# A change to a kernel

A Trainium2 kernel in raw Bass for eight cores. Each change is traced through the code before it is run; then its result is given, and at the end why.

## The inputs

From the reference program:

~~~python
D_MODEL = 1024
BATCH = 4
SEQ = 4096
DEPTH = 1
DEC_BATCH = 16
DEC_SEQ = 16
PAST_LEN = 2048
CHUNK = 64
D_MIX = D_MODEL
D_POOL = D_MIX // 2
D_CONV = D_MIX - D_POOL
POOL_WINDOWS = (2, 4, 8, 16)
N_POOL_GROUPS = len(POOL_WINDOWS)
POOL_GROUP = D_POOL // N_POOL_GROUPS
POOL_STATE = max(POOL_WINDOWS) - 1
N_CONV_HEADS = 8
CONV_WIDTH = 3
CONV_STATE = CONV_WIDTH - 1
D_IN = D_POOL + 3 * D_CONV
N_MEM = 256
N_XHEADS = 4
XHEAD_DIM = D_MODEL // N_XHEADS
D_FF = 4 * D_MODEL
EPS = 1e-6
kernel_name = 'hybrid_pool_conv_stream_encoder_step'
def setup_inputs(seed: int = 0) -> dict:
    key = jax.random.key(seed)
    ks = iter(jax.random.split(key, 40))
    def nrm(shape, scale):
        return jax.random.normal(next(ks), shape, jnp.float32) * scale
    def gain(shape):
        return 1.0 + nrm(shape, 0.05)
    L = DEPTH
    return {
        'x_prompt': nrm((BATCH, SEQ, D_MODEL), 1.0),
        'x_sample': nrm((DEC_BATCH, DEC_SEQ, D_MODEL), 1.0),
        'state_pool': nrm((L, DEC_BATCH, POOL_STATE, D_POOL), 1.0),
        'state_conv': nrm((L, DEC_BATCH, CONV_STATE, D_CONV), 1.0),
        'cache_mem_k': nrm((L, DEC_BATCH, N_MEM, N_XHEADS, XHEAD_DIM), 1.0),
        'cache_mem_v': nrm((L, DEC_BATCH, N_MEM, N_XHEADS, XHEAD_DIM), 1.0),
        'mem_prompt': nrm((BATCH, N_MEM, D_MODEL), 1.0),
        'g_mix_pre': gain((L, D_MODEL)),
        'w_in': nrm((L, D_MODEL, D_IN), D_MODEL ** -0.5),
        'w_pool': nrm((L, N_POOL_GROUPS, POOL_GROUP, POOL_GROUP), POOL_GROUP ** -0.5),
        'pool_scale': 0.5 + nrm((L, D_POOL), 0.1),
        'w_conv': nrm((L, CONV_WIDTH, D_CONV), CONV_WIDTH ** -0.5),
        'g_pool_out': gain((L, D_POOL)),
        'g_conv_out': gain((L, D_CONV)),
        'w_out': nrm((L, D_MIX, D_MODEL), D_MIX ** -0.5),
        'g_mix_post': gain((L, D_MODEL)),
        'g_mem': gain((L, D_MODEL)),
        'w_k': nrm((L, D_MODEL, N_XHEADS, XHEAD_DIM), D_MODEL ** -0.5),
        'w_v': nrm((L, D_MODEL, N_XHEADS, XHEAD_DIM), D_MODEL ** -0.5),
        'g_x_pre': gain((L, D_MODEL)),
        'w_q': nrm((L, D_MODEL, N_XHEADS, XHEAD_DIM), D_MODEL ** -0.5),
        'w_co': nrm((L, N_XHEADS, XHEAD_DIM, D_MODEL), D_MODEL ** -0.5),
        'g_x_post': gain((L, D_MODEL)),
        'g_ff_pre': gain((L, D_MODEL)),
        'w_up': nrm((L, D_MODEL, D_FF), D_MODEL ** -0.5),
        'w_down': nrm((L, D_FF, D_MODEL), D_FF ** -0.5),
        'g_ff_post': gain((L, D_MODEL)),
    }
~~~

## The kernel

This version passes the check below. Parts that the changes do not touch are left out, as marked.

~~~python
import numpy as np
import concourse.bass as bass
import concourse.mybir as mybir
from concourse.bass_utils import run_bass_kernel_spmd
F32 = mybir.dt.float32
BF16 = mybir.dt.bfloat16
AF = mybir.ActivationFunctionType
ALU = mybir.AluOpType
_ESZ = {F32: 4, BF16: 2, mybir.dt.int32: 4, mybir.dt.uint8: 1}
def _esz(dt):
    return _ESZ[dt]
def ap_rects(ap):
    t = ap.tensor
    name = t.name
    esz = _esz(ap.dtype)
    a = list(ap.ap)
    off = int(ap.offset)
    space = str(t.space)
    if "DRAM" in space.upper() or "HBM" in space.upper():
        lo = off
        hi = off
        for st, cnt in a:
# ... lines 23 to 32 left out
        c0 = off % rowlen
# ... lines 34 to 39 left out
    c0 = off % rowlen
# ... lines 41 to 71 left out
def _ov(r, q):
    return r[0] < q[1] and q[0] < r[1] and r[2] < q[3] and q[2] < r[3]
def _covers(big, small):
    return big[0] <= small[0] and big[1] >= small[1] and big[2] <= small[2] and big[3] >= small[3]
class Op:
    __slots__ = ("eng", "idx", "fn", "is_dma", "deps", "needs_signal", "sigval",
                 "sem", "semval", "name")
    def __init__(self, eng, fn, is_dma, name):
        self.eng = eng
        self.fn = fn
        self.is_dma = is_dma
        self.deps = {}
        self.needs_signal = False
        self.sigval = None
        self.sem = None
        self.semval = None
        self.name = name
# ... lines 89 to 106 left out
    def __init__(self, rect, writer, readers):
        self.rect = rect
        self.writer = writer
        self.readers = readers
class Prog:
    ENGS = ["pe", "act", "dve", "pool", "sp"]
    def __init__(self, nc, n_dma_sems=None):
        self.nc = nc
        self.ops = {e: [] for e in self.ENGS}
        self.state = {}
        self.n_dma_sems = n_dma_sems or {"sp": 20, "pool": 10, "act": 6}
        self.dma_rr = {e: 0 for e in self.ENGS}
        self.dma_last = {}
    def add(self, eng, fn, reads=(), writes=(), dma=False, name=""):
        op = Op(eng, fn, dma, name)
        op.idx = len(self.ops[eng])
        self.ops[eng].append(op)
        rkey = ("dma", id(op)) if dma else eng
        for ap in reads:
            tn, rects = ap_rects(ap)
            recs = self.state.setdefault(tn, [])
            for rect in rects:
                for rec in recs:
                    if _ov(rec.rect, rect):
                        if rec.writer is not None and rec.writer is not op:
                            op.deps.setdefault(rec.writer, "raw")
                            if op.deps[rec.writer] != "raw":
                                op.deps[rec.writer] = "raw"
                        rec.readers = [q for q in rec.readers if q[0] != rkey or not _covers(rect, q[1])]
                        rec.readers.append((rkey, rect, op))
        for ap in writes:
            tn, rects = ap_rects(ap)
            recs = self.state.setdefault(tn, [])
            for rect in rects:
                keep = []
                for rec in recs:
                    if _ov(rec.rect, rect):
                        if rec.writer is not None and rec.writer is not op:
                            op.deps.setdefault(rec.writer, "war")
                        for _, rr, rd in rec.readers:
                            if rd is not op and _ov(rr, rect):
                                op.deps.setdefault(rd, "war")
                        for piece in _minus(rec.rect, rect):
                            keep.append(Rec(piece, rec.writer, [q for q in rec.readers if _ov(q[1], piece)]))
                        continue
                    keep.append(rec)
                keep.append(Rec(rect, op, []))
                recs[:] = keep
        if dma:
            n = self.n_dma_sems[eng]
            slot = self.dma_rr[eng] % n
            self.dma_rr[eng] += 1
            prev = self.dma_last.get((eng, slot))
            op.sem = (eng, slot)
            op.semval = 16 if prev is None else prev.semval + 16
            if prev is not None:
                op.deps.setdefault(prev, "war")
            self.dma_last[(eng, slot)] = op
        return op
    def emit(self, final_wait_eng="sp"):
# ... lines 167 to 191 left out
        for e in ("pe", "act", "dve", "pool"):
            esem[e] = stack.enter_context(nc.semaphore("s_" + e))
        dsem = {}
        for e, n in self.n_dma_sems.items():
            for s in range(n):
                if (e, s) in self.dma_last:
                    dsem[(e, s)] = stack.enter_context(nc.semaphore("d_%s_%d" % (e, s)))
        def run(e, eng):
            seen = {}
            for op in self.ops[e]:
# ... lines 202 to 214 left out
                for kk, (k, v) in waits.items():
                    eng.wait_ge(k, v)
                    seen[kk] = v
                ins = op.fn(eng)
                if op.is_dma:
                    ins.then_inc(dsem[op.sem], 16)
                elif op.needs_signal:
                    ins.then_inc(esem[e], 1)
            if e == final_wait_eng:
# ... lines 224 to 227 left out
        with nc.Block() as block:
            @block.tensor
            def _(eng):
                run("pe", eng)
            @block.scalar
            def _(eng):
                run("act", eng)
            @block.vector
            def _(eng):
                run("dve", eng)
            @block.gpsimd
            def _(eng):
                run("pool", eng)
            @block.sync
            def _(eng):
                run("sp", eng)
        stack.close()
    def stats(self):
        return {e: len(self.ops[e]) for e in self.ENGS}
NCORES = 8
D = 1024
TP = 2048
EPS = 1e-6
RING = 6
XH = 16
NB = 8
XW = 16 + NB * 128 + 32
MW = NB * 128 + 32
UW = 16 + NB * 128 + 64
VW = 2 + NB * 128 + 36
U_TILES = [[(0, 272), (272, 528), (528, 784), (784, 1072)], [(16, 528), (528, 1040)]]
A_TILES = [[(14, 368), (368, 720), (720, 1072)], [(16, 528), (528, 1040)]]
P_TILES = [[(0, 528), (528, 1072)], [(16, 528), (528, 1040)]]
P_AT = [(12, 16), (4, 8)]
MAP_AT = [[[(1, 5), (1, 7), (1, 9), (1, 11)], [(2, 1), (2, 3), (2, 5), (2, 7)], [(2, 9), (2, 11), (3, 1), (3, 3)]],
          [[(1, 4), (1, 5), (1, 6), (1, 7)], [(2, 2), (2, 3), (2, 4), (2, 5)]]]
F_TILES = [[(16, 368), (368, 720), (720, 1072)], [(16, 528), (528, 1040)]]
Q_TILES = [F_TILES[0], [(16, 400), (400, 784), (784, 1040)]]
SMP = "s"
def _blocks():
    out = []
    for g in range(2):
        out += [("w_in", 0, 0), ("w_in", 0, 2), ("w_in", 0, 3), ("w_in", 0, 1), ("w_out", 0, 0), ("w_out", 0, 1)]
        out += [("w_q", 0, 0), ("w_q", 0, 1)]
        if g == 0:
            out += [("w_k", 0, 0), ("w_k", 0, 1), ("w_v", 0, 0), ("w_v", 0, 1)]
            out += [("w_co", 0, 0), ("w_co", 0, 1)]
        else:
            out += [("vw", 0, 0), ("vw", 0, 1)]
        out += [("w_up", 0, c) for c in range(8)]
        out += [("w_down", q, h) for h in range(2) for q in range(4)]
    return out
def build_program():
    nc = bass.Bass("TRN2", target_bir_lowering=False)
    P = Prog(nc, n_dma_sems={"sp": 24, "pool": 12, "act": 2})
    def din(name, shape, dt=F32):
        return nc.dram_tensor(name, list(shape), dt, kind="ExternalInput")
    def dout(name, shape, dt=F32):
        return nc.dram_tensor(name, list(shape), dt, kind="ExternalOutput")
# ... lines 287 to 301 left out
    kvsc = nc.dram_tensor("kvsc", [128, 2048], BF16, kind="Internal")
    vwsc = nc.dram_tensor("vwsc", [2, 128, 4096], BF16, kind="Internal")
    def sb(name, shape, dt=F32):
        return nc.alloc_sbuf_tensor(name, list(shape), dt)
    X = sb("X", [128, (NB + 1) * D])
    stg = sb("stg", [128, 2 * D])
    xT = sb("xT", [128, 8 * XW], BF16)
    mg = sb("mg", [128, 9216], BF16)
    un = sb("un", [128, 16896])
    ring = [sb("ring%d" % i, [128, 4096], BF16) for i in range(RING)]
    gp = sb("gp", [128, D])
    xsb = sb("xsb", [128, 2 * D], BF16)
    idf = sb("idf", [128, 128]); idb = sb("idb", [128, 128], BF16)
    ones = sb("ones", [128, 128], BF16); bd64 = sb("bd64", [128, 128], BF16)
    epsb = sb("epsb", [128, 1])
    gcs = sb("gcs", [128, 32]); pvt = sb("pvt", [128, 24]); psg = sb("psg", [128, 4])
# ... lines 318 to 320 left out
    psel = sb("psel", [128, 544])
    hu = sb("hu", [128, 64]); hv = sb("hv", [128, 8])
    psum = nc.alloc_psum_tensor("psum", [128, 4096], F32)
# ... lines 324 to 326 left out
    stgb = stg.bitcast(BF16)
    xsbf = xsb.bitcast(F32)
    def uf(off, n):
        return un[:, off // 4: off // 4 + n]
    def ub(off, n):
        return unb[:, off // 2: off // 2 + n]
# ... lines 333 to 336 left out
    def pick(ids):
        i = min(ids, key=lambda k: lru[k])
        lru_n[0] += 1
        lru[i] = lru_n[0]
        return i
    def bank():
        i = pick(bset[0])
        return psum[:, i * 512:(i + 1) * 512]
    def tbank():
        i = pick(tset[0])
        return psum[:, i * 512:(i + 1) * 512], psumb[:, i * 1024:(i + 1) * 1024]
    def pair():
        i = min((0, 2, 4), key=lambda k: max(lru[k], lru[k + 1]))
        lru_n[0] += 1
        lru[i] = lru[i + 1] = lru_n[0]
        return psum[:, i * 512:(i + 2) * 512]
    def mm(out, lhsT, rhs, start, stop):
        P.add("pe", lambda e: e.matmul(out, lhsT=lhsT, rhs=rhs, start=start, stop=stop),
              reads=[lhsT, rhs], writes=[out])
    def tr(out, in_, idn):
        P.add("pe", lambda e: e.transpose(out=out, in_=in_, identity=idn), reads=[in_, idn], writes=[out])
    def act(out, in_, func, scale=1.0, bias=None, accum=None):
        rd = [in_]
        wr = [out]
        kw = {}
        if bias is not None:
            kw["bias"] = bias
            rd.append(bias)
        if not isinstance(scale, float):
            rd.append(scale)
        if accum is not None:
            kw["accum_out"] = accum
            wr.append(accum)
        P.add("act", lambda e: e.activation(out=out, in_=in_, func=func, scale=scale, **kw), reads=rd, writes=wr)
    def tt(out, in0, in1, op):
        P.add("dve", lambda e: e.tensor_tensor(out=out, in0=in0, in1=in1, op=op), reads=[in0, in1], writes=[out])
    def ts(out, in0, s1, op0):
        rd = [in0] + ([] if isinstance(s1, float) else [s1])
        P.add("dve", lambda e: e.tensor_scalar(out=out, in0=in0, scalar1=s1, scalar2=None, op0=op0),
              reads=rd, writes=[out])
    def stt(out, in0, scalar, in1, op0, op1):
        rd = [in0, in1] + ([] if isinstance(scalar, float) else [scalar])
        P.add("dve", lambda e: e.scalar_tensor_tensor(out=out, in0=in0, scalar=scalar, in1=in1, op0=op0, op1=op1),
              reads=rd, writes=[out])
    def vcopy(out, in_):
        P.add("dve", lambda e: e.tensor_copy(out=out, in_=in_), reads=[in_], writes=[out])
    def vrecip(out, in_):
        P.add("dve", lambda e: e.reciprocal(out=out, in_=in_), reads=[in_], writes=[out])
    def vnegmax(out, in_):
        P.add("dve", lambda e: e.tensor_reduce(out=out, in_=in_, axis=mybir.AxisListType.X, op=ALU.max, negate=True),
              reads=[in_], writes=[out])
    def vmemset(ap, v):
        P.add("dve", lambda e: e.memset(ap, v), writes=[ap])
    def dma(q, out, in_, rd=True, wr=True):
        P.add(q, lambda e: e.dma_start(out=out, in_=in_), reads=[in_] if rd else [], writes=[out] if wr else [],
              dma=True)
    now = [0]
    inside = [False]
    order = [0]
    due = []
    def later(n, fn):
        order[0] += 1
        due.append((now[0] + n + (0 if inside[0] else 1), order[0], fn))
    def tick():
        now[0] += 1
        inside[0] = True
        while True:
            ready = [d for d in due if d[0] <= now[0]]
            if not ready:
                break
            d = min(ready, key=lambda r: r[0:2])
            due.remove(d)
            d[2]()
        inside[0] = False
    def drain():
        while due:
            tick()
    seq = _blocks()
    class Stream:
        def __init__(self):
            self.issued = 0
            self.pos = 0
            self.avail = list(range(RING))
            self.slot_of = {}
            self.held = []
        def view(self, i):
            return ring[self.slot_of[i]][:, :].rearrange("p (kc n) -> p kc n", kc=8)
        def load_first(self):
            wn, r, c = seq[0]
            self.slot_of[0] = self.avail.pop(0)
            dst = self.view(0)
            for k in range(2):
                src = wd[wn][r * 1024 + k * 512:r * 1024 + (k + 1) * 512, c * 512:(c + 1) * 512].rearrange(
                    "(kc p) n -> p kc n", p=128)
                d = dst[:, k * 4:(k + 1) * 4, :]
                P.add("pool", lambda e, src=src, d=d: e.dma_start(out=d, in_=src), reads=[halo] if k == 0 else [],
                      writes=[d], dma=True)
            self.issued = 1
            return dst[:, 0:4, :]
        def load(self, after=None):
            while self.issued < len(seq) and self.avail:
                wn, r, c = seq[self.issued]
                self.slot_of[self.issued] = self.avail.pop(0)
                if wn == "vw":
                    dma("pool", ring[self.slot_of[self.issued]][:, :], vwsc[c])
                    self.issued += 1
                    continue
                src = wd[wn][r * 1024:(r + 1) * 1024, c * 512:(c + 1) * 512].rearrange("(kc p) n -> p kc n", p=128)
                dst = self.view(self.issued)
                P.add("pool", lambda e, src=src, dst=dst: e.dma_start(out=dst, in_=src),
                      reads=[] if after is None else [after], writes=[dst], dma=True)
                self.issued += 1
        def next(self):
            i = self.pos
            self.pos += 1
            self.held.append(i)
            return self.view(i)
        def keep(self, k=0):
            return self.slot_of[self.held.pop(k)]
        def give(self, slot):
            self.avail.append(slot)
            self.load()
        def free(self, k=0):
            i = self.held.pop(k)
            self.avail.append(self.slot_of[i])
            self.load()
    stream = Stream()
    def rows(blk):
        return 32 if blk == SMP else 128
    def xcol(blk):
        return 16 + NB * 128 if blk == SMP else 16 + 128 * blk
    def Xs(blk):
        k = NB if blk == SMP else blk
        return X[0:rows(blk), k * D:(k + 1) * D]
    def stat(k, j, r):
        return st[0:r, k * 8 + j:k * 8 + j + 1]
    def skey(blk):
        return NB if blk == SMP else blk
    def rstd(ss, t, o, n):
        act(t, ss, AF.Ln, scale=1.0 / n, bias=epsb[0:t.shape[0], 0:1])
        act(o, t, AF.Exp, scale=-0.5)
    xs_rr = [0]
    def pre_a(Xap, r, key, on_act=False, xs=None, junk=None):
        if xs is None:
            k = xs_rr[0] % 2
            xs_rr[0] += 1
            xs = xsb[0:r, k * D:(k + 1) * D]
        act(xs if junk is None else junk, Xap, AF.Square, accum=stat(key, 3, r))
        rstd(stat(key, 3, r), stat(key, 4, r), stat(key, 5, r), D)
        if on_act:
            act(xs, Xap, AF.Copy, scale=stat(key, 5, r))
        else:
            ts(xs, Xap, stat(key, 5, r), ALU.mult)
        return xs
    def turn_rows(xs, r):
        tb = tbank()[1]
        for c in range(8):
            tr(tb[:, c * 128:c * 128 + r], xs[:, c * 128:(c + 1) * 128], idb[0:r, 0:r])
        return tb
    def pre_b(xs, r, gi, dst3):
        gain_out(turn_rows(xs, r), r, gi, dst3)
    def gain_out(tb, r, gi, dst3):
        src = tb.rearrange("p (c t) -> p c t", c=8)[:, :, 0:r]
        gb = gcs[:, gi * 8:(gi + 1) * 8].unsqueeze(2).to_broadcast([128, 8, r])
        tt(dst3, src, gb, ALU.mult)
    xT3 = xT[:, :].rearrange("p (c t) -> p c t", c=8)
    mg3 = mg[:, 0:8 * MW].rearrange("p (c t) -> p c t", c=8)
    def proj(w, jj, lo, hi):
        out = bank()[:, 0:hi - lo]
        for kc in range(8):
            mm(out, w[:, kc, jj * 128:(jj + 1) * 128], xT3[:, kc, lo:hi], kc == 0, kc == 7)
        return out
    WCO = lambda k, cc: pvt[:, 4 + k * 4 + cc: 5 + k * 4 + cc]
    GCO = lambda cc: pvt[:, 20 + cc:21 + cc]
    def load_gp(n):
        dma("sp", gp[:, :], gd[n][0:1, :].broadcast_to([128, D]), rd=False)
    U_OFF = 0
    V_OFF = 4 * UW * 4
    P_OFF = V_OFF + 4 * VW * 4
    S_OFF = P_OFF + 4 * MW * 2
    SW = [592, 528]
    sA_OFF = S_OFF
    sB_OFF = [sA_OFF + 16 * w for w in SW]
    SQ_OFF = [sB_OFF[g] + 12 * SW[g] for g in range(2)]
    RF_OFF = [SQ_OFF[0] + 3072, SQ_OFF[1] + 4096]
# ... lines 522 to 525 left out
    US = lambda g, lo, hi: U3[:, g, 16 + NB * 128:UW].rearrange("p (b c) -> p b c", b=2)[:, :, lo:hi]
    VS = lambda g, lo, hi: V3[:, g, 2 + NB * 128:VW].rearrange("p (b c) -> p b c", b=2)[:, :, lo:hi]
    PEND = 16 + NB * 128
    def b2(ap):
        return ap.rearrange("p (b c) -> p b c", b=2)
    def ev_u(g, ps, lo, hi, on_dve):
        h1 = min(hi, PEND)
        if on_dve:
            vcopy(U3[:, g, lo:h1], ps[:, 0:h1 - lo])
        else:
            act(U3[:, g, lo:h1], ps[:, 0:h1 - lo], AF.Copy)
        if hi > PEND:
            act(US(g, 16, 32), b2(ps[:, PEND - lo:hi - lo]), AF.Copy)
    def ev_C(cc, ps, lo, hi):
        l1 = max(lo, 14)
        h1 = min(hi, PEND)
        act(V3[:, cc, l1 - 14:h1 - 14], ps[:, l1 - lo:h1 - lo], AF.Copy)
        if hi > PEND:
            act(VS(cc, 2, 18), b2(ps[:, PEND - lo:hi - lo]), AF.Copy)
    def ev_h(cc, ps, lo, hi):
        l1 = max(lo, 14)
        h1 = min(hi, PEND)
        v = V3[:, cc, l1 - 14:h1 - 14]
        tt(v, ps[:, l1 - lo:h1 - lo], v, ALU.mult)
        if hi > PEND:
            v = VS(cc, 2, 18)
            tt(v, b2(ps[:, PEND - lo:hi - lo]), v, ALU.mult)
    def pool_ops(grp, lo, hi):
        l1 = max(lo, 16)
        h1 = UW if hi > PEND else hi
        W = h1 - l1 + 16
# ... lines 557 to 559 left out
        p1 = min(hi, PEND)
        n = p1 - l1
        cur = (sA[:, 0, :], sB[:, 0, :], sA[:, 2, :], sB[:, 2, :])
        def fin(g):
            w = 2 << g
            if grp == 0 and lo == 0:
                tt(cur[g][:, 16:32], cur[g][:, 16:32], invcs[:, g * 16:(g + 1) * 16], ALU.mult)
            stt(PL3[:, g, l1 - 16:p1 - 16], cur[g][:, 16:16 + n], 1.0 / w, U3[:, g, l1:p1], ALU.mult, ALU.subtract)
            if hi > PEND:
                cs = b2(cur[g][:, 16 + n:W])[:, :, 16:32]
                stt(b2(PL3[:, g, NB * 128:MW]), cs, 1.0 / w, US(g, 16, 32), ALU.mult, ALU.subtract)
        return [lambda: tt(sA[:, :, 1:W], u[:, :, 1:W], u[:, :, 0:W - 1], ALU.add),
                lambda: fin(0),
                lambda: tt(sB[:, :, 3:W], sA[:, 1:4, 3:W], sA[:, 1:4, 1:W - 2], ALU.add),
                lambda: fin(1),
                lambda: tt(sA[:, 2:4, 7:W], sB[:, 1:3, 7:W], sB[:, 1:3, 3:W - 4], ALU.add),
                lambda: fin(2),
                lambda: tt(sB[:, 2, 15:W], sA[:, 3, 15:W], sA[:, 3, 7:W - 8], ALU.add),
                lambda: fin(3)]
    nrm_rr = [0]
    rf_rr = [0]
    def norm_fin(grp, sq, n, wmat, cnt, src, scal, dst):
        k = nrm_rr[0] % 2
        o2 = tbank()[0][:, 0:n]
        mm(o2, wmat[:, :], sq, True, True)
        if wmat is ones:
            rf = xsbf[:, 512 * (rf_rr[0] % 2):512 * (rf_rr[0] % 2) + n]
            rf_rr[0] += 1
        else:
            rf = uf(RF_OFF[grp] + 2048 * k, n)
            nrm_rr[0] += 1
        act(rf, o2, AF.Ln, scale=1.0 / cnt, bias=epsb[:, 0:1])
        act(rf, rf, AF.Exp, scale=-0.5)
        later(1, lambda: stt(dst, src, scal, rf, ALU.mult, ALU.mult))
    sq_rr = [0]
    map_rr = [0]
    def sq_slot(grp, n, in_map=False):
        if in_map:
            k = map_rr[0] % 4
            map_rr[0] += 1
            return stgb[:, 512 * k:512 * k + n]
        k = sq_rr[0] % 4
        sq_rr[0] += 1
        return mg[:, 8736:8736 + n] if k == 3 and grp == 0 else ub(SQ_OFF[grp] + 1024 * k, n)
    def pool_map(grp, g, lo, hi):
        l1 = max(lo, 16) - 16
        h1 = hi - 16
        n = h1 - l1
        out = bank()[:, 0:n]
        mm(out, wpool[:, g * 128:(g + 1) * 128], PL3[:, g, l1:h1], True, True)
        sq = sq_slot(grp, n, True)
        act(sq, out, AF.Square, scale=pvt[:, g:g + 1])
        later(2 if grp == 0 else 1, lambda: norm_fin(grp, sq, n, ones, 128, out, psg[:, g:g + 1], mg3[:, g, l1:h1]))
    def conv_a(grp, cc):
        act(Z3[:, cc, 0:NB * 128], V3[:, cc, 0:NB * 128], AF.Copy, scale=WCO(0, cc))
        if grp == 0:
            act(b2(Z3[:, cc, NB * 128:MW]), VS(cc, 0, 16), AF.Copy, scale=WCO(0, cc))
    def conv_b(grp, cc, k):
        z = Z3[:, cc, 0:NB * 128]
        stt(z, V3[:, cc, k:k + NB * 128], WCO(k, cc), z, ALU.mult, ALU.add)
        if grp == 0:
            z = b2(Z3[:, cc, NB * 128:MW])
            stt(z, VS(cc, k, k + 16), WCO(k, cc), z, ALU.mult, ALU.add)
    def mix_B(grp, w, cc, lo, hi):
        lo = max(lo, 16)
        n = hi - lo
        ps = proj(w, cc, lo, hi)
        y = Z3[:, cc, lo - 16:hi - 16]
        tt(y, ps, y, ALU.mult)
        sq = sq_slot(grp, n)
        act(sq, y, AF.Square)
        later(3, lambda: norm_fin(grp, sq, n, bd64, 64, y, GCO(cc), mg3[:, 4 + cc, lo - 16:hi - 16]))
    def state_out(grp, src, n, dst):
        ms = stg[0:n, D:D + 512]
        tb = tbank()[0]
        for g in range(4):
            tr(tb[0:n, g * 128:(g + 1) * 128], src(g), idf[:, :])
        vcopy(ms, tb[0:n, :])
        dma("sp", dst, ms, wr=False)
    USs = U3[:, :, 16 + NB * 128:UW].rearrange("p g (b c) -> p g b c", b=2)
    VSs = V3[:, :, 2 + NB * 128:VW].rearrange("p g (b c) -> p g b c", b=2)
    def phase_units(grp, ph):
        nt = len(A_TILES[grp])
        if ph == 0:
            return [(jj, tile) for tile in U_TILES[grp] for jj in range(4)]
        if ph == 1:
            return [(jj, A_TILES[grp][t]) for t in range(nt) for jj in range(4)]
        if ph == 2:
            return [(jj, A_TILES[grp][t]) for jj in range(4) for t in range(nt)]
        if nt == 2:
            return [(jj, A_TILES[grp][t]) for t in range(nt) for jj in range(4)]
        return [(j2 + jj, A_TILES[grp][t]) for j2 in (0, 2) for t in range(nt) for jj in range(2)]
    def stage_A(grp, fill):
        tiles = A_TILES[grp]
        poolq = []
        convq = []
        conv_done = [0] * 4
        maps = {}
        for tm, at in enumerate(MAP_AT[grp]):
            for g in range(4):
                maps[at[g]] = (g, tm)
        def pool_some(n):
            for _ in range(n):
                if poolq:
                    poolq.pop(0)[1]()
        def conv_some():
            if convq:
                cc, k = convq.pop(0)
                conv_b(grp, cc, k)
                conv_done[cc] += 1
        def conv_start(cc):
            conv_a(grp, cc)
            convq.extend([(cc, 1), (cc, 2)])
        n_all = 0
        for ph in range(4):
            w = stream.next()
            units = phase_units(grp, ph)
            for n, (jj, (lo, hi)) in enumerate(units):
# ... lines 678 to 680 left out
                if ph == 0:
                    ev_u(jj, proj(w, jj, lo, hi), lo, hi, grp == 0 and n in (5, 7, 9, 11))
                elif ph == 1:
                    ev_C(jj, proj(w, jj, lo, hi), lo, hi)
                elif ph == 2:
                    ev_h(jj, proj(w, jj, lo, hi), lo, hi)
                    if (lo, hi) == tiles[-1]:
                        later(1, lambda jj=jj: conv_start(jj))
                else:
                    while conv_done[jj] < 2:
# ... lines 691 to 700 left out
                if grp == 1 or ph == 3 or n % 2 == 1 or n > 7:
                    conv_some()
                if ph == 3 and n == 3:
                    if grp == 0:
                        vt = mgf[:, 4352:4368]
                        vcopy(hv[:, :].rearrange("p (g c) -> p g c", g=4), V3[:, :, NB * 128:NB * 128 + 2])
                        vcopy(vt.rearrange("p (g b c) -> p g b c", g=4, b=2), VSs[:, :, :, 16:18])
                        later(3, lambda vt=vt: state_out(grp, lambda g: vt[:, g * 4:(g + 1) * 4], 4, o_conv_s[:, :]))
                    else:
                        later(3, lambda: state_out(grp, lambda g: V3[:, g, NB * 128:NB * 128 + 2], 2, o_conv_p[:, :]))
                n_all += 1
            if ph == 1:
                while poolq:
                    pool_some(1)
                vcopy(hu[:, :].rearrange("p (g c) -> p g c", g=4), U3[:, :, PEND - 16:PEND])
                if grp == 0:
                    ut = mgf[:, 4224:4352]
                    vcopy(ut.rearrange("p (g b c) -> p g b c", g=4, b=2), USs[:, :, :, 16:32])
                    later(3, lambda ut=ut: state_out(grp, lambda g: ut[:, g * 32:(g + 1) * 32], 32, o_pool_s[:, :]))
                else:
                    later(3, lambda: state_out(grp, lambda g: hu[:, g * 16:(g + 1) * 16], 16, o_pool_p[:, :]))
            stream.free()
        assert not convq and not poolq
    o_rr = [0]
    aq = []
    def weave():
        if aq:
            attn_half(*aq.pop(0))
    def from_mg(blk, kc):
        c0 = xcol(blk) - 16
        return mg3[:, kc, c0:c0 + rows(blk)]
    def from_p(blk, kc):
        if blk == SMP:
            return mgs3[:, kc, :]
        return PT3[blk // 4][:, kc, (blk % 4) * 128:(blk % 4 + 1) * 128]
    def out_block(blk, ws, gi, lhs):
        r = rows(blk)
        c0 = xcol(blk) - 16
        ps = pair()[0:r, :]
        key = skey(blk)
        for h in range(2):
            for kc in range(8):
                mm(ps[:, h * 512:(h + 1) * 512], lhs(blk, kc), ws[h][:, kc, :], kc == 0, kc == 7)
            if h == 0:
                weave()
                tick()
        k = o_rr[0] % 2
        o_rr[0] += 1
        O = stg[0:r, k * D:(k + 1) * D]
        junk = stgb[0:r, k * 2 * D:k * 2 * D + D]
        act(junk, ps, AF.Square, accum=stat(key, 0, r))
        rstd(stat(key, 0, r), stat(key, 1, r), stat(key, 2, r), D)
        stt(O, ps, stat(key, 2, r), gp[0:r, :], ALU.mult, ALU.mult)
        xb = Xs(blk)
        P.add("pool", lambda e: e.tensor_tensor(out=xb, in0=xb, in1=O, op=ALU.add), reads=[xb, O], writes=[xb])
        def p2():
            xs = pre_a(xb, r, key, False, None, junk)
            later(4, lambda: pre_b(xs, r, gi, xT3[:, :, c0 + 16:c0 + 16 + r]))
        later(2, p2)
        weave()
        tick()
    Q_OFF = 0
    PT_OFF = 16896
    PB_OFF = PT_OFF + 16384
    KVP_OFF = PB_OFF + 4096
    KVS_OFF = KVP_OFF + 8192
    MT_OFF = 63488
    qT3 = ub(Q_OFF, 8 * MW).rearrange("p (c t) -> p c t", c=8)
    kT_p = ub(KVP_OFF, 2048)
    kvn = [mg[:, 6144:8192], ub(KVP_OFF + 4096, 2048)]
    vT = mg[:, 4096:6144]
    mgs3 = mg[:, 8448:8704].rearrange("p (c t) -> p c t", c=8)
    kT_s = [ub(KVS_OFF + 4096 * b, 2048) for b in range(2)]
    vS_s = [ub(KVS_OFF + 8192 + 4096 * b, 2048) for b in range(2)]
    ckb = [ub(PT_OFF + 4096 * b, 2048) for b in range(2)]
    KVO = [mgf[:, 0:1024], mgf[:, 1024:2048]]
    mT3 = ub(MT_OFF, 2048).rearrange("p (c t) -> p c t", c=8)
    PT3 = [ub(PT_OFF + 8192 * k, 4096).rearrange("p (c t) -> p c t", c=8) for k in range(2)]
    def q_unit(w, half, jj, lo, hi):
        ps = proj(w, jj, lo, hi)
        act(qT3[:, half * 4 + jj, lo - 16:hi - 16], ps, AF.Copy, scale=0.0625)
    p_rr = [0]
    attn_done = set()
    in_co = [0]
    PTS3 = ub(61952, 256).rearrange("p (c t) -> p c t", c=8)
    def attn_half(key, hp):
# ... lines 787 to 801 left out
                   e2 == 0, e2 == 1)
        vnegmax(nm, bk.rearrange("p (h m) -> p h m", h=2))
        k = p_rr[0] % 4
        p_rr[0] += 1
        pb = ub(PB_OFF + 1024 * k, 512)[0:r, :]
        def s2():
            for h in range(2):
                act(pb[:, h * 256:(h + 1) * 256], bk[:, h * 256:(h + 1) * 256], AF.Exp,
                    bias=nm[:, h:h + 1], accum=den[:, h:h + 1])
            def s3():
                vrecip(rd, den)
                for h in range(2):
                    ph = pb[:, h * 256:(h + 1) * 256]
                    ts(ph, ph, rd[:, h:h + 1], ALU.mult)
                def s4():
                    tb = tbank()[1]
                    for c in range(4):
                        tr(tb[:, c * r:(c + 1) * r], pb[:, c * 128:(c + 1) * 128], idb[0:r, 0:r])
                    vcopy(dst, tb[:, 0:4 * r].rearrange("p (c t) -> p c t", c=4))
                    later(1, lambda: attn_done.add((key, hp)))
                later(1 + in_co[0], s4)
            later(1, s3)
        later(1, s2)
    def pv_sample():
        for s in range(2):
            out = bank()[:, 0:128]
            for j in range(8):
                for mc in range(2):
                    mm(out[:, j * 16:(j + 1) * 16], vS_s[s][:, mc * D + j * 128:mc * D + (j + 1) * 128],
                       PTS3[:, (j // 2) * 2 + mc, 16 * s:16 * s + 16], mc == 0, mc == 1)
            vcopy(mgs3[:, :, 16 * s:16 * s + 16], out.rearrange("p (j t) -> p j t", j=8))
    def ck_unit(i):
        b, mc = i // 2, i % 2
        tb = tbank()[1]
        for j in range(8):
            tr(tb[:, j * 128:(j + 1) * 128], ckb[b][:, mc * D + j * 128:mc * D + (j + 1) * 128], idb[:, :])
        vcopy(kT_s[b].rearrange("p (j m) -> p j m", j=8)[:, :, mc * 128:(mc + 1) * 128],
              tb.rearrange("p (j m) -> p j m", j=8))
    def kv_phase(i, after):
        dstT = (kT_p, vT)[i].rearrange("p (j m) -> p j m", j=8)
        nat = kvn[i]
        n = 0
        for half in range(2):
            w = stream.next()
            for mc in range(2):
                out = bank()
                for kc in range(8):
                    mm(out, mT3[:, kc, mc * 128:(mc + 1) * 128], w[:, kc, :], kc == 0, kc == 7)
                c = mc * D + half * 512
                if mc == 0:
                    vo = KVO[i][:, half * 512:(half + 1) * 512]
                    act(vo, out, AF.Copy)
                    vcopy(nat[:, c:c + 512], vo)
                else:
                    act(nat[:, c:c + 512], out, AF.Copy)
                def turn(half=half, mc=mc, c=c):
                    tb = tbank()[1]
                    for jj in range(4):
                        tr(tb[:, jj * 128:(jj + 1) * 128], nat[:, c + jj * 128:c + (jj + 1) * 128], idb[:, :])
                    vcopy(dstT[:, half * 4:half * 4 + 4, mc * 128:(mc + 1) * 128],
                          tb[:, 0:512].rearrange("p (j m) -> p j m", j=4))
                later(2, turn)
                after(n)
                n += 1
# ... lines 866 to 868 left out
    def vw_phase(wco, vw):
        for hd in range(4):
            for mc in range(2):
                c = hd * 2 + mc
                for h in range(2):
                    out = bank()
# ... lines 875 to 888 left out
        in_co[0] = 0
# ... lines 890 to 923 left out
        in_co[0] = 1
# ... lines 925 to 941 left out
    def up_unit(w, c, jj, lo, hi):
        ps = proj(w, jj, lo, hi)
        h = hid3[:, c * 4 + jj, lo - 16:hi - 16]
        act(h, ps, AF.Relu)
        tt(h, h, h, ALU.mult)
    def stage_up(grp):
# ... lines 948 to 950 left out
        order = [(c, t) for c in (0, 1) for t in range(nt - 1)] + [(c, nt - 1) for c in (0, 1)]
# ... lines 952 to 957 left out
        for c in range(2, 8):
# ... lines 959 to 963 left out
            stream.free()
    def obuf(blk):
        k = skey(blk)
        return mgf[0:rows(blk), k * 512:(k + 1) * 512]
    def stage_down(grp, hook):
        bset[0], tset[0] = list(range(7)), [7]
# ... lines 970 to 973 left out
        for h in range(2):
            ws = [stream.next() for _ in range(4)]
            for si, sub in enumerate(subs):
                bks = {b: bank() for b in sub}
                for q in range(4):
                    for b in sub:
                        r = rows(b)
                        c0 = xcol(b) - 16
                        if b == SMP:
                            for kc in range(8):
                                j = kc % 4
                                mm(bks[b][32 * j:32 * j + 32, :], hid3[:, q * 8 + kc, c0:c0 + r], ws[q][:, kc, :],
                                   q == 0 and kc < 4, q == 3 and kc >= 4)
                            if q == 3:
                                act(smx, bks[b], AF.Copy)
                                later(1, lambda h=h: smp_sum(grp, h))
                        else:
                            for kc in range(8):
                                mm(bks[b], hid3[:, q * 8 + kc, c0:c0 + r], ws[q][:, kc, :],
                                   q == 0 and kc == 0, q == 3 and kc == 7)
                            if q == 3:
                                down_evac(grp, h, b, bks[b])
                        hook(h, n)
                        n += 1
                        tick()
                    if si == 1:
                        stream.free()
        bset[0], tset[0] = list(range(6)), [6, 7]
    smx = psel[:, 32:544]
    def smp_sum(grp, h):
        out = bank()[0:32, :]
        mm(out, psel[:, 0:32], smx, True, True)
        down_evac(grp, h, SMP, out)
    def down_evac(grp, h, b, ps):
        r = rows(b)
        key = skey(b)
        if h == 0:
            O = obuf(b)
            act(O, ps, AF.Square, accum=stat(key, 6, r))
            act(stat(key, 6, r), stat(key, 6, r), AF.Identity, scale=1.0 / D, bias=epsb[0:r, 0:1])
            tt(O, ps, gp[0:r, 0:512], ALU.mult)
            return
        k = o_rr[0] % 2
        o_rr[0] += 1
        O = stg[0:r, k * D:k * D + 512]
        act(O, ps, AF.Square, accum=stat(key, 7, r))
        act(stat(key, 1, r), stat(key, 7, r), AF.Ln, scale=1.0 / D, bias=stat(key, 6, r))
        act(stat(key, 2, r), stat(key, 1, r), AF.Exp, scale=-0.5)
        tt(O, ps, gp[0:r, 512:1024], ALU.mult)
        xb = Xs(b)
        def fin():
            stt(xb[:, 0:512], obuf(b), stat(key, 2, r), xb[:, 0:512], ALU.mult, ALU.add)
            r0 = 0 if b == SMP else (grp * NB + b) * 128
            last = grp == 1 and b == NB - 1
            if last:
                dma("act", yp[r0:r0 + 128, 0:512], xb[:, 0:512], wr=False)
            stt(xb[:, 512:1024], O, stat(key, 2, r), xb[:, 512:1024], ALU.mult, ALU.add)
            if b == SMP:
                dma("sp", ysm[:, :], xb, wr=False)
            elif last:
                dma("sp", yp[r0:r0 + 128, 512:1024], xb[:, 512:1024], wr=False)
            else:
                dma("sp", yp[r0:r0 + 128, :], xb, wr=False)
        fin()
    def xrow(grp, b):
        r0 = (grp * NB + b) * 128
        return xp[r0:r0 + 128, :]
    halo = stg[0:16, 0:D]
    memx = [uf(PT_OFF + 8192, 1024), uf(PT_OFF + 12288, 1024)]
    xs_pro = [ub(P_OFF + 2048 * i, 1024) for i in range(4)]
    xs_mem = [ub(KVP_OFF + 2048 * i, 1024) for i in range(2)]
    stT = mgf[0:32, 0:512]
    scT = mgf[0:4, 512:1024]
    dma("sp", halo, xh[:, :], rd=False)
    first = stream.load_first()
    dma("sp", Xs(0), xrow(0, 0), rd=False)
    dma("sp", idf[:, :], ident[:, :], rd=False)
    dma("sp", gcs[:, :], gcol[:, :], rd=False)
    dma("sp", Xs(1), xrow(0, 1), rd=False)
    P.add("sp", lambda e: e.dma_start(out=Xs(2), in_=xrow(0, 2)), reads=[first], writes=[Xs(2)], dma=True)
    for b in (3, 4):
        dma("sp", Xs(b), xrow(0, b), rd=False)
# ... lines 1056 to 1059 left out
    dma("sp", Xs(SMP), xsm[:, :], rd=False)
    P.add("pool", lambda e: e.dma_start(out=wpool[:, :].rearrange("p (g d) -> p g d", g=4),
                                        in_=w_pool.rearrange("g c d -> c g d")),
          reads=[Xs(3)], writes=[wpool[:, :]], dma=True)
    stream.load(after=Xs(4))
    vmemset(epsb[:, :], EPS)
    vmemset(ones[:, :], 1.0)
    vmemset(ub(S_OFF, 512), 1.0)
    vmemset(bd64[:, :], 0.0)
# ... lines 1069 to 1075 left out
    tt(psel[:, 0:32], idf[:, 0:32], idf[:, 32:64], ALU.add)
    tt(psel[:, 0:32], psel[:, 0:32], idf[:, 64:96], ALU.add)
    tt(psel[:, 0:32], psel[:, 0:32], idf[:, 96:128], ALU.add)
    pre_q = [(halo, 16, 9, 0, xT3[:, :, 0:16])]
    for b in (0, 1, 2, 3, 4, 5, 6, 7, SMP):
        pre_q.append((Xs(b), rows(b), skey(b), 0, xT3[:, :, xcol(b):xcol(b) + rows(b)]))
    pre_xs = [xs_pro[k % 4][0:q[1], :] for k, q in enumerate(pre_q)]
    pre_tb = {}
    def c_a(k):
        xap, r, key, gi, dst = pre_q[k]
        act(pre_xs[k], xap, AF.Square, accum=stat(key, 3, r))
        rstd(stat(key, 3, r), stat(key, 4, r), stat(key, 5, r), D)
    def c_s(k):
        xap, r, key, gi, dst = pre_q[k]
        ts(pre_xs[k], xap, stat(key, 5, r), ALU.mult)
    def c_t(k):
        pre_tb[k] = turn_rows(pre_xs[k], pre_q[k][1])
    def c_g(k):
        xap, r, key, gi, dst = pre_q[k]
        gain_out(pre_tb.pop(k), r, gi, dst)
    warm = ub(S_OFF, 512)
    def c_w(n):
        out = bank()
        for _ in range(n):
            mm(out, ones[:, :], warm, True, True)
    def chain(text):
        for w in text.split():
            {"A": c_a, "S": c_s, "T": c_t, "G": c_g, "W": c_w}[w[0]](int(w[1:]))
    CHAIN = {0: "A3", 2: "A4", 3: "W8 S3 T3 G3 W8 S4 T4 G4 A5 A6 W4", 4: "A7", 5: "S5 T5 S6 G5 A8", 6: "T6 G6", 7: "S7 A9",
             8: "T7 S8 G7", 9: "T8 G8", 10: "S9", 11: "W3 T9 G9 W2"}
    chain("W11 A0 A1 S0 T0 G0 W2 A2 S1 T1 G1 W7 S2 T2 G2 W5")
    def states_in():
        tb = tbank()[0]
        for g in range(4):
            tr(tb[:, g * 32:(g + 1) * 32], stT[:, g * 128:(g + 1) * 128], idf[0:32, 0:32])
            tr(tb[:, 128 + g * 4:132 + g * 4], scT[:, g * 128:(g + 1) * 128], idf[0:4, 0:4])
        vcopy(USs[:, :, :, 0:16], tb[:, 0:128].rearrange("p (g b c) -> p g b c", g=4, b=2))
        vcopy(VSs[:, :, :, 0:2], tb[:, 128:144].rearrange("p (g b c) -> p g b c", g=4, b=2))
    def fill0(phase, n, total):
        if phase == 0:
            chain(CHAIN.get(n, ""))
            if n == 13:
                states_in()
            elif n == 15:
                tt(psg[:, :], pvt[:, 0:4], pvt[:, 16:20], ALU.mult)
        elif phase == 2 and n == 0:
            load_gp("g_mix_post")
    def fill1(phase, n, total):
        if (phase, n) == (2, 0):
            for b in range(NB):
                dma("sp", Xs(b), xrow(1, b), rd=False)
    mem_xs = [None, None]
    def mem_step(u):
        if u in (1, 3):
            mem_xs[u // 2] = pre_a(memx[u // 2], 128, 10 + u // 2, False, xs_mem[u // 2])
        elif u in (5, 6):
            mc = u - 5
            pre_b(mem_xs[mc], 128, 3, mT3[:, :, mc * 128:(mc + 1) * 128])
    def hook0(h, n):
        if h:
            return
        if n == 0:
            for j in range(2):
                dma("sp", stg[:, j * D:(j + 1) * D], xrow(1, j), rd=False)
        j = n // 4
        if j < NB and n % 4 == 1:
            sl = stg[:, (j % 2) * D:(j % 2 + 1) * D]
            xs = pre_a(sl, 128, 12 + j % 2)
            if j + 2 < NB:
                dma("sp", sl, xrow(1, j + 2), rd=False)
            dst = xT3[:, :, xcol(j):xcol(j) + 128]
            P.add("sp", lambda e: e.dma_start(out=dst, in_=xs, transpose=True), reads=[xs], writes=[dst], dma=True)
            later(7, lambda: tt(dst, dst, gcs[:, 0:8].unsqueeze(2).to_broadcast([128, 8, 128]), ALU.mult))
    def cache_loads():
        for mc in range(2):
            dma("sp", memx[mc], mem[mc * 128:(mc + 1) * 128, :], rd=False)
        for b in range(2):
            P.add("pool", lambda e, b=b: e.dma_start(out=ckb[b].rearrange("p (mc n) -> p mc n", mc=2),
                                                     in_=ck[b].rearrange("(mc p) n -> p mc n", p=128)),
                  writes=[ckb[b]], dma=True)
            P.add("pool", lambda e, b=b: e.dma_start(out=vS_s[b].rearrange("p (mc n) -> p mc n", mc=2),
                                                     in_=cv[b].rearrange("(mc p) n -> p mc n", p=128)),
                  writes=[vS_s[b]], dma=True)
    for grp in range(2):
        if grp == 1:
# ... lines 1161 to 1163 left out
        stage_A(grp, fill0 if grp == 0 else fill1)
        later(5, cache_loads if grp == 0 else lambda: dma("sp", kT_p, kvsc[:, :]))
        ws = [stream.next(), stream.next()]
        for b in ([0, 1, 2, 3, SMP, 4, 5, 6, 7] if grp == 0 else range(NB)):
# ... lines 1168 to 1173 left out
        stage_up(grp)
        stage_down(grp, hook0 if grp == 0 else lambda h, n: None)
        if grp == 0:
            load_gp("g_mix_post")
# ... lines 1178 to 1181 left out
_CACHE = {}
def _get_program():
    if "nc" not in _CACHE:
        _CACHE["nc"], _CACHE["P"] = build_program()
    return _CACHE["nc"]
def kernel(x_prompt, x_sample, state_pool, state_conv, cache_mem_k, cache_mem_v, mem_prompt,
# ... lines 1188 to 1227 left out
    R = res.results
# ... lines 1229 to 1246 left out
~~~

## The check

Each version is built for the chip and then run in the instruction-level simulator with its race detector on. The run must end, and the outputs must be finite and agree with the reference within bounds. A version can fail by a data race, a semaphore race, a deadlock, NaN or inf, wrong values, a read of memory that it has not written, or a refusal by the build. The simulator fills memory that was never written with NaN and refuses most reads of bytes that still belong to an earlier tile. The race detector takes semaphore waits and drains, with what follows from them, as order. Queue order serves between TensorE's matmuls and transposes, except in the row-tile case below; on another engine it does not order a compute instruction's write after an earlier compute instruction's read, whatever the distance. It also counts as data races, when nothing orders them, two engines on one PSUM bank and 32-partition quadrant, reads included; two matmuls from different row tiles of one tiling mode into one bank and quadrant; and two Pool instructions in which different Q7 cores both read or both write the same 16 partitions, the cores being counted from each operand's start partition. A wait on an engine's compute instruction covers its earlier compute instructions. Most reads of SBUF or PSUM bytes last written under another tensor's name are refused, padding included.

## Change 1, to the kernel above

~~~diff
--- before.py
+++ after.py
@@ -259,7 +259,7 @@
 A_TILES = [[(14, 368), (368, 720), (720, 1072)], [(16, 528), (528, 1040)]]
 P_TILES = [[(0, 528), (528, 1072)], [(16, 528), (528, 1040)]]
 P_AT = [(12, 16), (4, 8)]
-MAP_AT = [[[(1, 5), (1, 7), (1, 9), (1, 11)], [(2, 1), (2, 3), (2, 5), (2, 7)], [(2, 9), (2, 11), (3, 1), (3, 3)]],
+MAP_AT = [[[(1, 8), (1, 9), (1, 10), (1, 11)], [(2, 3), (2, 5), (2, 7), (2, 9)], [(2, 11), (3, 0), (3, 2), (3, 4)]],
           [[(1, 4), (1, 5), (1, 6), (1, 7)], [(2, 2), (2, 3), (2, 4), (2, 5)]]]
 F_TILES = [[(16, 368), (368, 720), (720, 1072)], [(16, 528), (528, 1040)]]
 Q_TILES = [F_TILES[0], [(16, 400), (400, 784), (784, 1040)]]
@@ -609,7 +609,7 @@
         mm(out, wpool[:, g * 128:(g + 1) * 128], PL3[:, g, l1:h1], True, True)
         sq = sq_slot(grp, n, True)
         act(sq, out, AF.Square, scale=pvt[:, g:g + 1])
-        later(2 if grp == 0 else 1, lambda: norm_fin(grp, sq, n, ones, 128, out, psg[:, g:g + 1], mg3[:, g, l1:h1]))
+        later(1, lambda: norm_fin(grp, sq, n, ones, 128, out, psg[:, g:g + 1], mg3[:, g, l1:h1]))
     def conv_a(grp, cc):
         act(Z3[:, cc, 0:NB * 128], V3[:, cc, 0:NB * 128], AF.Copy, scale=WCO(0, cc))
         if grp == 0:
@@ -733,6 +733,7 @@
         if blk == SMP:
             return mgs3[:, kc, :]
         return PT3[blk // 4][:, kc, (blk % 4) * 128:(blk % 4 + 1) * 128]
+    void = psel.bitcast(BF16)[:, 64:64 + D]
     def out_block(blk, ws, gi, lhs):
         r = rows(blk)
         c0 = xcol(blk) - 16
@@ -744,18 +745,19 @@
             if h == 0:
                 weave()
                 tick()
+        par = o_rr[0] % 2 == 0
         k = o_rr[0] % 2
         o_rr[0] += 1
         O = stg[0:r, k * D:(k + 1) * D]
-        junk = stgb[0:r, k * 2 * D:k * 2 * D + D]
+        junk = void[0:r, :]
         act(junk, ps, AF.Square, accum=stat(key, 0, r))
         rstd(stat(key, 0, r), stat(key, 1, r), stat(key, 2, r), D)
-        stt(O, ps, stat(key, 2, r), gp[0:r, :], ALU.mult, ALU.mult)
+        tt(O, ps, gp[0:r, :], ALU.mult)
         xb = Xs(blk)
-        P.add("pool", lambda e: e.tensor_tensor(out=xb, in0=xb, in1=O, op=ALU.add), reads=[xb, O], writes=[xb])
+        stt(xb, O, stat(key, 2, r), xb, ALU.mult, ALU.add)
         def p2():
-            xs = pre_a(xb, r, key, False, None, junk)
-            later(4, lambda: pre_b(xs, r, gi, xT3[:, :, c0 + 16:c0 + 16 + r]))
+            xs = pre_a(xb, r, key, par, None, junk)
+            later(3, lambda: pre_b(xs, r, gi, xT3[:, :, c0 + 16:c0 + 16 + r]))
         later(2, p2)
         weave()
         tick()
@@ -1009,14 +1011,14 @@
         key = skey(b)
         if h == 0:
             O = obuf(b)
-            act(O, ps, AF.Square, accum=stat(key, 6, r))
+            act(O if grp == 0 else void[0:r, 0:512], ps, AF.Square, accum=stat(key, 6, r))
             act(stat(key, 6, r), stat(key, 6, r), AF.Identity, scale=1.0 / D, bias=epsb[0:r, 0:1])
             tt(O, ps, gp[0:r, 0:512], ALU.mult)
             return
         k = o_rr[0] % 2
         o_rr[0] += 1
         O = stg[0:r, k * D:k * D + 512]
-        act(O, ps, AF.Square, accum=stat(key, 7, r))
+        act(O if grp == 0 else void[0:r, 512:1024], ps, AF.Square, accum=stat(key, 7, r))
         act(stat(key, 1, r), stat(key, 7, r), AF.Ln, scale=1.0 / D, bias=stat(key, 6, r))
         act(stat(key, 2, r), stat(key, 1, r), AF.Exp, scale=-0.5)
         tt(O, ps, gp[0:r, 512:1024], ALU.mult)
~~~

### Trace

1. Hunks in order.
 - `MAP_AT[0]`: the twelve (phase, unit) places of `pool_map` for group 0 move. Touches `PL3`, `mg3`, the `stgb` squares and banks from `bank()`.
 - `pool_map`: delay to `norm_fin` is 1 for both groups.
 - `void`: a BF16 view of `psel`, columns 64 to 1088.
 - `out_block`: junk moves from `stg` to `void`. `stt(O, ps, stat...)` becomes `tt(O, ps, gp)`. The Pool add becomes a DVE `stt` into `xb`. `par` selects ACT for the scaling in `pre_a`, and `pre_b` comes after 3 ticks.
 - `down_evac`: in group 1 both Squares write `void` instead of `O`.

2. Map places. Group 0 has 16 units in phase 0 and 12 in each later phase, so (1, 11), (2, 11) and (3, 4) all exist, and no key repeats. Does a map precede its pooled input? The first four ran from (1, 5) before and now start at (1, 8), later. The second tile (368, 720) starts at (2, 3) and the third at (2, 11). The end of phase 1 runs `while poolq: pool_some(1)`, so every queued pooling operation is recorded by then. The enqueueing lines of `stage_A` are left out, but the first tile only moves later. This closes.

3. Delay 1 in `pool_map`. The bank `out` is read by the `stt` inside `norm_fin`, one tick after its call. A shorter delay records that read sooner, so LRU has fewer chances to hand out the bank before the read is on record. The squares rotate over four slots of 512 BF16, bytes 0 to 4095 of `stg`; their `mm` read is also recorded sooner. `state_out` uses `stg[0:n, D:D + 512]`, from byte 4096. Closed.

4. Extent of `void`. `psel` has 544 F32 columns, which is 1088 BF16. `64:64 + 1024` ends exactly at 1088, and 64 BF16 is 32 F32, so the selector `psel[:, 0:32]` is untouched. `void` covers exactly the bytes of `smx`.

5. Is `smx` live while `void` is written? `smx` is written by `act(smx, bks[b], AF.Copy)` and read by `smp_sum` one tick later. That happens only for `SMP`, whose block belongs to group 0. In group 0 `down_evac` keeps `O`, so a neighbour's Square cannot land between them. `out_block` runs before `stage_up`. In group 1 the last `smx` read is a PE matmul recorded on tensor `psel`, and a later ACT write depends on it by the `rd` loop. The matmul reads all 128 partitions and the Copy writes all of them. Closed.

6. Can two ACT writes of `void` lack order? Each Square also gives an accumulator, `stat(key, 0)`, 3, 6 or 7, and the next ACT operation (`Ln` or `Identity`) reads that statistic. The dependency is "raw" on the Square itself, so a later writer stands behind it. The same-engine filter in `emit` is left out, but the raw dependency is needed by the passing code for the value itself. Closed.

7. The new `stt(xb, O, stat(key, 2, r), xb, ALU.mult, ALU.add)`. `O` and `xb` are SBUF F32 tiles at partition 0, the scalar is `[r, 1]`, and output equals `in1` exactly. The value is ps*gp*rstd + x, the same product as before. `stat(key, 2)` comes from ACT and is listed in `reads`. With `par` true, `act(xs, Xap, AF.Copy, scale=stat(key, 5, r))` lists the scale and writes a full `xsb` slot. Block n's p2 is recorded two ticks after its call and `pre_b` three later, one tick before p2 of block n+2 reuses that slot at two ticks per block. Closed.

8. PSUM readers in `out_block`. Earlier form: ACT `act(junk, ps, AF.Square, accum=stat(key, 0, r))`, then `rstd`, then DVE `stt(O, ps, stat(key, 2, r), ...)`. The DVE read of `ps` waited on `stat(key, 2)`, hence on the Square. New form: DVE `tt(O, ps, gp[0:r, :], ALU.mult)` names neither a statistic nor `void`. What orders the two reads?
 - `Prog.add` for reads creates a dependency only on `rec.writer`; an earlier reader gives none.
 - For writes, ACT writes `void` and `stat`; DVE writes `O` in `stg`. They share no rectangle.
 First block, k = 0, `pair()` giving for example banks 0 and 1: both instructions depend on the PE matmuls into the two banks. When PE's signal arrives, ACT streams banks 0 and 1 while DVE is free to do the same. Earlier uses of `stg[0:128, 0:1024]` are map squares and other older work; a wait on those does not cover this new Square. Middle block 4, k = 0: `O`'s last access is DVE's own `stt` of block 2. Last block: the same. The later `stt(xb...)` waits for `rstd`, but it stands after the `tt`.

9. Does a rounding of rectangles inside `ap_rects` close it? That part is left out. Even if PSUM rectangles were widened to whole banks, the printed read path still links a reader only to a writer. The left-out lines of `emit` cannot be assumed to add reader pairs. The printed code elsewhere has such pairs ordered through data, or avoids them: `vnegmax` feeds the `Exp` bias, and for `mc == 0` `kv_phase` copies `nat` from `vo`, not from `out`.

10. The PSUM page of the Trainium skill states that two engines on the same bank and 32-partition quadrant at once collide, ScalarE and VectorE reads included. The check counts that as a data race.

11. `down_evac`. In group 0 ACT and DVE both write `O`, and the write-after-write record holds the `tt` behind the Square. In group 1 the Square writes `void[0:r, 0:512]` or `void[0:r, 512:1024]` while `tt(O, ps, gp...)` writes `obuf` or `stg`, so that link is gone and bank `ps` is read by both engines unordered. The same pattern, met later.

12. Weighing. Map timing, aliasing with `smx`, extents and arithmetic hold. The unordered pair of PSUM reads in step 8 comes first, at the first `out_block` of group 0, and recurs in each block; step 11 repeats it. A happens-before detector reports it whatever the timing. The only doubt is the left-out part of `emit`. The forecast is a data race by PSUM bank conflict.

Verdict before the run: it fails with a data race (chance of passing: 12 in 100).

### Result

The version failed with a data race.

~~~text
PsumBankConflict: PSUM bank conflict (core 0): DVE READ(psum) and the earlier Activation READ(psum) both use PSUM bank 2, partitions 0-31, and nothing orders them: the earlier instruction is Activation instruction #139 and engine DVE is only synchronized with Activation instructions through #136.
Prior Instruction I-5990 : ACT Activation out=[dt.bfloat16@psel_set+64:[[1088, 128], [1, 1024]], dt.float32@st_set:[[128, 128], [1, 1]]] in=[dt.float32@psum_set+1024:[[4096, 128], [1, 1024]], 0, 1, 0] func=ActivationFunctionType.Square  update:S[s_act]++1
Current Instruction I-7693 : DVE TensorTensor out=[dt.float32@stg_set:[[2048, 128], [1, 1024]]] in=[dt.float32@psum_set+1024:[[4096, 128], [1, 1024]], dt.float32@gp_set:[[1024, 128], [1, 1024]]] op=AluOpType.mult  update:S[s_dve]++1
~~~

## Trying a fix

Step 8: DVE instruction I-7693, `tt(O, ps, gp[0:r, :], ALU.mult)`, reads PSUM bank 2 without waiting for Activation #139, the Square; DVE is synchronized through #136. A repair must make the product wait on that Square's statistic, here and at step 11's two products.

~~~diff
--- before.py
+++ after.py
@@ -369,6 +369,7 @@
             wr.append(accum)
         P.add("act", lambda e: e.activation(out=out, in_=in_, func=func, scale=scale, **kw), reads=rd, writes=wr)
-    def tt(out, in0, in1, op):
-        P.add("dve", lambda e: e.tensor_tensor(out=out, in0=in0, in1=in1, op=op), reads=[in0, in1], writes=[out])
+    def tt(out, in0, in1, op, after=None):
+        P.add("dve", lambda e: e.tensor_tensor(out=out, in0=in0, in1=in1, op=op),
+              reads=[in0, in1] + ([] if after is None else [after]), writes=[out])
     def ts(out, in0, s1, op0):
         rd = [in0] + ([] if isinstance(s1, float) else [s1])
@@ -753,5 +754,5 @@
         act(junk, ps, AF.Square, accum=stat(key, 0, r))
         rstd(stat(key, 0, r), stat(key, 1, r), stat(key, 2, r), D)
-        tt(O, ps, gp[0:r, :], ALU.mult)
+        tt(O, ps, gp[0:r, :], ALU.mult, stat(key, 0, r))
         xb = Xs(blk)
         stt(xb, O, stat(key, 2, r), xb, ALU.mult, ALU.add)
@@ -1014,5 +1015,5 @@
             act(O if grp == 0 else void[0:r, 0:512], ps, AF.Square, accum=stat(key, 6, r))
             act(stat(key, 6, r), stat(key, 6, r), AF.Identity, scale=1.0 / D, bias=epsb[0:r, 0:1])
-            tt(O, ps, gp[0:r, 0:512], ALU.mult)
+            tt(O, ps, gp[0:r, 0:512], ALU.mult, stat(key, 6, r))
             return
         k = o_rr[0] % 2
@@ -1022,5 +1023,5 @@
         act(stat(key, 1, r), stat(key, 7, r), AF.Ln, scale=1.0 / D, bias=stat(key, 6, r))
         act(stat(key, 2, r), stat(key, 1, r), AF.Exp, scale=-0.5)
-        tt(O, ps, gp[0:r, 512:1024], ALU.mult)
+        tt(O, ps, gp[0:r, 512:1024], ALU.mult, stat(key, 7, r))
         xb = Xs(b)
         def fin():
~~~

The statistic's last writer is the Square or, for `stat(key, 6, r)`, the `Identity` that itself waits for the Square, so the declared read gives DVE a raw dependency covering the bank read. Every wait points backwards in recorded order, so no cycle arises, and no memory is added. A second fault may have been hidden, most likely in the reuse of `void`, `O` or `xsb`, but the printed dependencies cover each; passing is likely. Chance of passing: 87 in 100.

The patched version passed the check.

The run confirms that the declared statistic puts each product behind its Square, so the patch cures the fault, group 1 included, though on a chip it was not run. "Must make the product wait on that Square's statistic" is too narrow: shared written bytes would order the pair too. In the first half of `down_evac` the product also waits for `Identity`, slightly more than needed. The change stays whole. The word that "the printed dependencies cover each" reuse of `void`, `O` and `xsb` rests also on the left-out lines of `run`, which turn dependencies into waits.

## Why change 1 failed

The deciding rule, two engines on one bank and 32-partition quadrant with reads included, comes from the check and the Trainium skill's PSUM page. Before the change, two links protected the pair in `out_block`: `stat(key, 2, r)` as operand of the DVE `stt`, and `junk`, whose bytes lay inside `O`. The change removed both. The shared output `O` protected the pair in `down_evac`.

A chip could be harmed too, where the two reads overlap in time: the page measured ScalarE-read against VectorE-read collisions, with status 1004 and mostly wrong data for the readers. This kernel on a chip: not run.

The trace in hindsight. The forecast was right. Step 8 decided it.

Details in four steps are false. Step 1, "the twelve (phase, unit) places of `pool_map` for group 0 move": eleven move, and the last map of the first tile keeps (1, 11); nothing turns on it. Step 5, "read by `smp_sum` one tick later": `later` adds 1 outside a tick, so it is the second tick; the step still holds, because `down_evac` in group 0 does not write `void`. Step 7, "p2 is recorded two ticks after its call": for the same reason it is the third; `pre_b` is then the sixth and the slot's reuse the seventh, and the one-tick margin stands. Step 8, "Middle block 4, k = 0": in group 0's first pass `SMP` comes before it, so k = 1 and the last `stt` on that `O` is block 3's. In group 1 the last `stt` is block 2's as stated, but k is again 1 if each of group 0's nine blocks passes `out_block` twice (those calls are partly left out) and the second half of `down_evac` once, which leaves `o_rr` at 27.

Steps 2, 5, 6, 7 and 9 leaned on left-out lines. The message settles step 9's doubt about `emit`. Step 11's second fault, in group 1, was not reached by the failing run; the patched version orders those reads as well, and keeps `void`.

To carry over. When a change drops a statistic operand or redirects a junk output, check every pair of ACT and DVE reads of one PSUM bank and 32-partition quadrant for a remaining data link or wait, because a tracker that ties reads only to writers gives none.
